# A change to a kernel

A Trainium2 kernel in Tile for eight cores. Each change is traced through the code before it is run; then its result is given, and at the end why.

## The inputs

From the reference program:

~~~python
D_MODEL = 1024
BATCH = 1
SEQ = 1024
DEPTH = 2
NSA_HEADS = 8
NSA_KV_GROUPS = 2
NSA_HPG = NSA_HEADS // NSA_KV_GROUPS
NSA_HEAD_DIM = 64
NSA_WIDTH = NSA_HEADS * NSA_HEAD_DIM
NSA_KV_WIDTH = NSA_KV_GROUPS * NSA_HEAD_DIM
NSA_N_KV = 6
CMP_BLOCK = 32
CMP_STRIDE = 16
SEL_BLOCK = 64
SEL_TOP_N = 16
WINDOW = 512
NSA_QBLOCK = 64
POOL_WINDOWS = (2, 4, 8, 16)
POOL_GROUPS = len(POOL_WINDOWS)
POOL_WIDTH = D_MODEL - NSA_WIDTH
POOL_GROUP_DIM = POOL_WIDTH // POOL_GROUPS
A_IN = NSA_WIDTH + NSA_N_KV * NSA_KV_WIDTH + 3 * NSA_HEADS + POOL_WIDTH
GLA_HEADS = 4
GLA_KEY_WIDTH = D_MODEL // 2
GLA_VAL_WIDTH = D_MODEL
GLA_DK = GLA_KEY_WIDTH // GLA_HEADS
GLA_DV = GLA_VAL_WIDTH // GLA_HEADS
GLA_GATE_RANK = 16
GLA_TAU = 16.0
GLA_CHUNK = 64
C_IN = 2 * GLA_KEY_WIDTH + 2 * GLA_VAL_WIDTH + GLA_GATE_RANK
D_FF = 4 * D_MODEL
N_EVEN = (DEPTH + 1) // 2
N_ODD = DEPTH // 2
ALPHA = (2 * DEPTH) ** 0.25
BETA = (8 * DEPTH) ** -0.25
LN_EPS = 1e-5
MASK_VALUE = -1e30
def setup_float32(seed: int = 0) -> dict:
    key = jax.random.key(0)
    ks = jax.random.split(key, 24)
    def nrm(k, shape, scale):
        return jax.random.normal(k, shape, jnp.float32) * scale
    DH = NSA_HEAD_DIM
    return {
        "x": nrm(ks[0], (BATCH, SEQ, D_MODEL), 1.0),
        "a_w_in": nrm(ks[1], (N_EVEN, D_MODEL, A_IN), D_MODEL ** -0.5),
        "a_cmp_pos": nrm(ks[2], (N_EVEN, 2, CMP_BLOCK, DH), 0.1),
        "a_cmp_w1": nrm(ks[3], (N_EVEN, 2, CMP_BLOCK * DH, DH), (CMP_BLOCK * DH) ** -0.5),
        "a_cmp_b1": nrm(ks[4], (N_EVEN, 2, DH), 0.02),
        "a_cmp_w2": nrm(ks[5], (N_EVEN, 2, DH, DH), DH ** -0.5),
        "a_pool_w": nrm(ks[6], (N_EVEN, POOL_GROUPS, POOL_GROUP_DIM, POOL_GROUP_DIM), POOL_GROUP_DIM ** -0.5),
        "a_pool_scale": 1.0 + nrm(ks[7], (N_EVEN, POOL_WIDTH), 0.1),
        "a_w_out": nrm(ks[8], (N_EVEN, D_MODEL, D_MODEL), BETA * D_MODEL ** -0.5),
        "c_w_in": nrm(ks[9], (N_ODD, D_MODEL, C_IN), D_MODEL ** -0.5),
        "c_gate_w2": nrm(ks[10], (N_ODD, GLA_GATE_RANK, GLA_KEY_WIDTH), GLA_GATE_RANK ** -0.5),
        "c_gate_b": nrm(ks[11], (N_ODD, GLA_KEY_WIDTH), 0.1),
        "c_norm_g": 1.0 + nrm(ks[12], (N_ODD, GLA_DV), 0.1),
        "c_w_out": nrm(ks[13], (N_ODD, D_MODEL, D_MODEL), BETA * D_MODEL ** -0.5),
        "ln1_g": 1.0 + nrm(ks[14], (DEPTH, D_MODEL), 0.05),
        "ln1_b": nrm(ks[15], (DEPTH, D_MODEL), 0.02),
        "ln2_g": 1.0 + nrm(ks[16], (DEPTH, D_MODEL), 0.05),
        "ln2_b": nrm(ks[17], (DEPTH, D_MODEL), 0.02),
        "mlp_w1": nrm(ks[18], (DEPTH, D_MODEL, D_FF), D_MODEL ** -0.5),
        "mlp_w2": nrm(ks[19], (DEPTH, D_FF, D_MODEL), BETA * D_FF ** -0.5),
    }
def setup_float32(seed=0):
    import zlib
    import numpy as np
    out = dict(_drawn_inputs(seed))
    spreads = {}
    factors = {'a_cmp_pos': 8.0, 'a_cmp_b1': 24.772, 'c_gate_b': 5.588, 'c_norm_g': 2.812}
    for name, (base, spread) in spreads.items():
        noise = np.random.default_rng([zlib.crc32(name.encode()), seed]).standard_normal(out[name].shape)
        drawn = base * np.exp(spread * noise) if base else spread * noise
        out[name] = __import__('jax').numpy.asarray(drawn.astype(out[name].dtype))
    for name, factor in factors.items():
        out[name] = (out[name] * factor).astype(out[name].dtype)
    return out
def setup_inputs():
    return {k: jnp.asarray(v).astype(jnp.bfloat16) for k, v in setup_float32(0).items()}
~~~

## The kernel

This version passes the check below.

~~~python
import numpy as np
import ml_dtypes
import concourse.bass as bass
from concourse import mybir
from concourse.libnrt import PhysicalAddress, get_dma_mask_from_physical, logical_to_physical_core_id
ACT = mybir.ActivationFunctionType
OP = mybir.AluOpType
AX = mybir.AxisListType
BF = mybir.dt.bfloat16
F32 = mybir.dt.float32
NEG = -1e30
ALPHA = 4.0 ** 0.25
EPS = 1e-5
NR2 = 5
POOLW = (2, 4, 8, 16)
G8 = [list(range(8))]
def input_shard_spec():
    return {
        "a_pool_w": (None, ("core_a", "core_b"), None, "hbm"),
        "a_pool_scale": (None, ("core_a", "core_b", "hbm")),
    }
def _consts():
    i = np.arange(128)
    eye = np.eye(128)
    cmask = np.where(i[None, :] <= i[:, None], 0.0, NEG)
    wmask = np.where(i[None, :] > i[:, None], 0.0, NEG)
    t = np.arange(1024)
    c = np.arange(128)
    ok = (16 * c[None, :] + 31 <= t[:, None]) & (c[None, :] < 63)
    cm = np.where(ok, 0.0, NEG)
    cmn = cm[:, :64].reshape(8, 128, 64).transpose(1, 0, 2).reshape(128, 512)
    big = np.concatenate([eye, cmask, cmask.T, wmask, wmask.T, cmn, cm.T], axis=1)
    bands = np.zeros((4, 128, 3, 128))
    for g, w in enumerate(POOLW):
        d = i[None, :] - i[:, None]
        bands[g, :, 0] = np.where((d + 128) < w, 1.0 / w, 0.0)
        inw = (d >= 0) & (d < w)
        bands[g, :, 1] = np.where(inw, 1.0 / w, 0.0) - eye
        bands[g, :, 2] = np.where(inw, 1.0 / np.minimum(i[None, :] + 1, w), 0.0) - eye
    bf = ml_dtypes.bfloat16
    same = (i[:, None] // 64) == (i[None, :] // 64)
    tri_b = np.where(same & (i[:, None] <= i[None, :]), -1.0 / 16, 0.0)
    tri_l = np.where(i[:, None] > i[None, :], -1.0 / 16, 0.0)
    caus = np.where(i[:, None] <= i[None, :], 1.0, 0.0)
    f = np.concatenate([tri_b, tri_l, caus], axis=1).astype(np.float32)
    return big.astype(bf), bands.reshape(512, 384).astype(bf), f
def kernel(tc, ins, outs):
    nc = tc.nc
    big_np, bands_np, f_np = _consts()
    big_d = nc.inline_tensor(big_np, name="cbig")
    bands_d = nc.inline_tensor(bands_np, name="cbands")
    f_d = nc.inline_tensor(f_np, name="cf32")
    pid = nc.sync.partition_id()
    V, S, T, P = nc.vector, nc.scalar, nc.tensor, nc.gpsimd
    x = ins["x"][0]
    awin = ins["a_w_in"][0]
    sync_dep = mybir.DependencyInfo(mybir.DependencyClass.Sync, mybir.DependencyReason.DATA)
    E = mybir.EngineType
    S.preload_act_table_set("natural_log_exp_and_others")
    with tc.sbuf_pool(name="ps_", bufs=1) as cst, \
            tc.sbuf_pool(name="act", bufs=1) as sb, \
            tc.sbuf_pool(name="ring", bufs=10) as ring, \
            tc.psum_pool(name="psb", bufs=4) as psb:
        psw_cm = tc.psum_pool(name="psw", bufs=2)
        psw = psw_cm.__enter__()
        def bank(dt=F32):
            if dt == BF:
                return psb.tile([128, 1024], BF, name="bank", tag="bank")
            return psb.tile([128, 512], F32, name="bank", tag="bank")
        def wide():
            return psw.tile([128, 1024], F32, name="wide", tag="wide")
        def exchange(dst, src, **kw):
            with tc.collective(replica_groups=G8, shared_outs=[dst], sems=1) as cc:
                (recv,) = cc.sems
                inc = cc.remote_dma_broadcast_einops(dst, src, remote_sem=recv, **kw)
                cc.wait_inc(recv, inc, acquire=[dst])
                return cc.last_trigger
        asb_cm = tc.sbuf_pool(name="asb", bufs=1)
        asb = asb_cm.__enter__()
        wr = awin.rearrange("(k p) c -> p k c", p=128)
        wkv = asb.tile([128, 8, 768], BF, name="wkv")
        wq = asb.tile([128, 8, 512], BF, name="wq")
        wgu = asb.tile([128, 8, 536], BF, name="wgu")
        msk = asb.tile([128, 2176], BF, name="msk")
        nc.sync.dma_start(out=wkv[:, :, 0:384], in_=wr[:, :, 512:896])
        nc.sync.dma_start(out=msk[:, 0:640], in_=big_d[:, 0:640])
        xown = cst.tile([128, 1024], BF, name="xown")
        nc.sync.dma_start(out=xown[:], in_=x[bass.ds(pid * 128, 128), :])
        nc.sync.dma_start(out=wkv[:, :, 384:768], in_=wr[:, :, 896:1280])
        nc.sync.dma_start(out=wq[:], in_=wr[:, :, 0:512])
        nc.sync.dma_start(out=wgu[:, :, 0:280], in_=wr[:, :, 1280:1560])
        nc.sync.dma_start(out=wgu[:, :, 280:536], in_=wr[:, :, 1560:1816])
        wb = asb.tile([128, 32, 128], BF, name="wb")
        P.memset(wb[0:64, :, 64:128], 0.0)
        P.memset(wb[64:128, :, 0:64], 0.0)
        for j in range(2):
            js = slice(j * 64, (j + 1) * 64)
            nc.sync.dma_start(out=wb[js, :, js], in_=ins["a_cmp_w1"][0, j].rearrange("(s d) o -> d s o", d=64))
        big = cst.tile([128, 128], BF, name="big")
        eye = big[:]
        cmask = msk[:, 128:256]
        cmaskT = msk[:, 256:384]
        wmask = msk[:, 384:512]
        wmaskT = msk[:, 512:640]
        cmn = msk[:, 640:1152].rearrange("p (i c) -> p i c", i=8)
        cmt = msk[:, 1152:2176]
        V.tensor_copy(big[:], msk[:, 0:128])
        vt = cst.tile([68, 128], BF, name="vt")
        V.memset(vt[:], 0.0)
        pos = asb.tile([32, 2, 64], BF, name="pos")
        nc.sync.dma_start(out=pos[:], in_=ins["a_cmp_pos"][0].rearrange("j s d -> s j d"))
        bsc = asb.tile([128, 2], BF, name="bsc")
        nc.sync.dma_start(out=bsc[:, 0:1], in_=ins["a_cmp_b1"][0].rearrange("j (o e) -> (j o) e", e=1))
        nc.sync.dma_start(out=bsc[64:128, 1:2], in_=ins["a_pool_scale"][0].rearrange("(o e) -> o e", e=1))
        cw2 = asb.tile([128, 128], BF, name="cw2")
        P.memset(cw2[:], 0.0)
        bands = asb.tile([128, 3, 128], BF, name="bands")
        pw = asb.tile([128, 128], BF, name="pw")
        P.memset(pw[:, 0:64], 0.0)
        fc = cst.tile([128, 384], F32, name="fc")
        cwa = cst.tile([128, 8, 16], BF, name="cwa")
        cwin = ins["c_w_in"][0].rearrange("(k p) c -> p k c", p=128)
        gw2 = cst.tile([128, 512], BF, name="gw2")
        P.memset(gw2[:], 0.0)
        def second_loads():
            res = [
                nc.sync.dma_start(out=bands[:].rearrange("p a b -> p (a b)"),
                                  in_=bands_d[bass.ds(pid // 2 * 128, 128), :]),
                nc.sync.dma_start(out=pw[:, 64:128], in_=ins["a_pool_w"][0, 0]),
            ]
            for j in range(2):
                js = slice(j * 64, (j + 1) * 64)
                res.append(nc.sync.dma_start(out=cw2[js, js], in_=ins["a_cmp_w2"][0, j]))
            res.append(nc.sync.dma_start(out=msk[:, 640:2176], in_=big_d[:, 640:2176]))
            for i in res:
                tc.add_manual_dep(i.ins, trig.ins.name, sync_dep, reason="exchange first")
        def late_loads():
            for n, nm in enumerate(("ln1_g", "ln1_b", "ln2_g", "ln2_b")):
                nc.sync.dma_start(out=vt[n * 16:(n + 1) * 16, :],
                                  in_=ins[nm][:, :].rearrange("i (k p) -> (i k) p", p=128))
            nc.sync.dma_start(out=vt[66:68, :],
                              in_=ins["c_norm_g"][:, :].rearrange("a (k p) -> (a k) p", p=128))
            nc.sync.dma_start(out=fc[:], in_=f_d[:, :])
            nc.sync.dma_start(out=cwa[:], in_=cwin[:, :, 3072:3088])
            nc.sync.dma_start(out=gw2[0:16, :], in_=ins["c_gate_w2"][0])
            nc.sync.dma_start(out=gw2[16:17, :], in_=ins["c_gate_b"][:, :])
        epst = cst.tile([128, 2], F32, name="epst")
        V.memset(epst[:, 0:1], EPS / ALPHA ** 2)
        V.memset(epst[:, 1:2], EPS)
        F = 776
        snd = asb.tile([128, 8, F], BF, name="snd")
        rcv = asb.tile([128, 8, F], BF, name="rcv")
        P.memset(snd[64:128, :, 0:256], 1.0)
        P.memset(snd[64:128, :, 384:512], 0.0)
        P.memset(snd[:, :, 576:577], 1.0)
        P.memset(snd[:, :, 641:642], 1.0)
        P.memset(snd[:, :, 773:776], 0.0)
        xoT = asb.tile([128, 8, 128], BF, name="xoT")
        for n in range(2):
            xps = bank(BF)
            for k in range(4):
                T.transpose(xps[:, k * 128:(k + 1) * 128], xown[:, n * 512 + k * 128:n * 512 + (k + 1) * 128], eye)
            (V.tensor_copy if n else S.copy)(xoT[:, n * 4:n * 4 + 4, :],
                                             xps[:, 0:512].rearrange("p (k t) -> p k t", k=4))
        def projT(w, cols):
            p = bank()
            for m, c0 in enumerate(cols):
                for k in range(8):
                    T.matmul(p[:, m * 128:(m + 1) * 128], w[:, k, c0:c0 + 128], xoT[:, k, :],
                             start=(k == 0), stop=(k == 7))
            return p
        def dup(eng, out, src, shape):
            src = src.unsqueeze(1).to_broadcast(shape)
            (eng.copy if eng is S else eng.tensor_copy)(out, src)
        for cols, places, eng in (((0, 128), ((0, 256), (64, 256)), S), ((256, 512), ((0, 0), (0, 128)), V)):
            kvp = projT(wkv, cols)
            for m, (lo, c0) in enumerate(places):
                for g in range(2):
                    dup(eng, snd[lo:lo + 64, g * 4:g * 4 + 4, c0:c0 + 128],
                        kvp[g * 64:(g + 1) * 64, m * 128:(m + 1) * 128], [64, 4, 128])
        vp = bank()
        for m, c0 in enumerate((384, 640)):
            for k in range(8):
                T.matmul(vp[:, m * 128:(m + 1) * 128], xoT[:, k, :], wkv[:, k, c0:c0 + 128],
                         start=(k == 0), stop=(k == 7))
        for m, c0 in enumerate((512, 577)):
            for g in range(2):
                dup(S, snd[:, g * 4:g * 4 + 4, c0:c0 + 64],
                    vp[:, m * 128 + g * 64:m * 128 + g * 64 + 64], [128, 4, 64])
        qp = projT(wq, (0, 128, 256, 384))
        q4 = qp[:].rearrange("p (m t) -> p m t", m=4)
        V.tensor_scalar(snd[0:64, 0:8:2, 384:512], q4[0:64], 0.125, None, op0=OP.mult)
        V.tensor_scalar(snd[0:64, 1:8:2, 384:512], q4[64:128], 0.125, None, op0=OP.mult)
        for n in range(2):
            upj = bank()
            c0, w = (0, 280) if n == 0 else (280, 256)
            for k in range(8):
                T.matmul(upj[:, 0:w], xoT[:, k, :], wgu[:, k, c0:c0 + w], start=(k == 0), stop=(k == 7))
            if n == 0:
                S.copy(snd[:, :, 770:773], upj[:, 0:24].rearrange("p (s e) -> p s e", s=8))
            u4 = upj[:, w - 256:w].rearrange("p (g c) -> p g c", g=2)
            (V.tensor_copy if n else S.copy)(
                snd[:, n * 4:n * 4 + 4, 642:770].rearrange("p (g e) c -> p g e c", g=2),
                u4.unsqueeze(2).to_broadcast([128, 2, 2, 128]))
        trig = exchange(rcv[:], snd[:], rearrange="R p S f -> S p R f")
        rd = []
        gate = [trig, 3]
        def rdma(dst, src):
            i = nc.sync.dma_start(out=dst, in_=src)
            n = len(rd)
            if gate[1] > 0:
                gate[1] -= 1
                tc.add_manual_dep(i.ins, gate[0].ins.name, sync_dep, reason="exchange first")
            if n >= 3:
                tc.add_manual_dep(i.ins, rd[n - 3].ins.name, sync_dep, reason="few loads in flight")
            rd.append(i)
        second_loads()
        pools = [ring] * 10
        taken = [0]
        def slot():
            p = pools[taken[0] % len(pools)]
            taken[0] += 1
            return p.tile([128, 4096], BF, name="rw", tag="rw")
        def rload(k, src):
            t = slot()
            v = t[:].rearrange("p (k c) -> p k c", k=k)
            for n in range(2):
                ks = slice(n * k // 2, (n + 1) * k // 2)
                rdma(v[:, ks], src[:, ks])
            return v
        aw = ins["a_w_out"][0]
        def load_wo():
            res = []
            for n in range(2):
                cs = slice(n * 512, (n + 1) * 512)
                v = slot()[:].rearrange("p (k c) -> p k c", k=8)
                rdma(v[0:64], aw[0:512, cs].rearrange("(r p) c -> p r c", p=64))
                rdma(v[64:128], aw[512:1024, cs].rearrange("(r p) c -> p r c", p=64))
                res.append(v)
            return res
        def load_mlp(l, cs):
            w1 = ins["mlp_w1"][l].rearrange("(k p) c -> p k c", p=128)
            w2 = ins["mlp_w2"][l].rearrange("(m k p) c -> m p k c", p=128, k=4)
            res = []
            for c in cs:
                a = rload(8, w1[:, :, c * 512:(c + 1) * 512])
                b = rload(4, w2[c])
                res.append((a, b))
            return res
        def load_cw(n):
            return rload(8, cwin[:, :, n * 512:(n + 1) * 512])
        wo = load_wo()
        mlp0 = load_mlp(0, range(1))
        late_loads()
        mlp0 += load_mlp(0, range(1, 2))
        posT = asb.tile([128, 32], BF, name="posT")
        bias1 = asb.tile([128, 1], F32, name="bias1")
        psc = asb.tile([128, 1], F32, name="psc")
        pps = bank(BF)
        T.transpose(pps[:, 0:32], pos[:].rearrange("s j d -> s (j d)"), eye[0:32, 0:32])
        V.tensor_copy(posT[:], pps[:, 0:32])
        cp2 = bank()
        for s in range(32):
            T.matmul(cp2[:, 0:1], wb[:, s, :], posT[:, s:s + 1], start=(s == 0), stop=(s == 31))
        V.tensor_tensor(bias1[:], cp2[:, 0:1], bsc[:, 0:1], op=OP.add)
        V.tensor_scalar(psc[64:128], bsc[64:128, 1:2], 1.0 / ALPHA, None, op0=OP.mult)
        vT = cst.tile([128, 68], F32, name="vT")
        vTa = cst.tile([128, 68], F32, name="vTa")
        def vectors():
            vps = bank(BF)
            T.transpose(vps[:, 0:68], vt[:], eye[0:68, 0:68])
            V.tensor_copy(vT[:], vps[:, 0:68])
            V.tensor_scalar(vTa[:], vT[:], 1.0 / ALPHA, None, op0=OP.mult)
        qd = asb.tile([128, 3, 8, 128], BF, name="qd")
        nm = asb.tile([128, 3, 8], F32, name="nm")
        def row_max(i):
            qz = rcv[:, i, 384:512]
            groups = [(0, 1)] if i < 4 else [(0,), (1,)]
            for bs in groups:
                sn = wide()
                for n, b in enumerate(bs):
                    j0 = 0 if b == 0 else max(0, i - 4)
                    nt = i - j0 + 1
                    for t0 in range(0, nt, 4):
                        t1 = min(nt, t0 + 4)
                        far = b == 1 and t0 == 0 and i >= 4
                        o = sn[:, n * 512 + t0 * 128:n * 512 + t1 * 128]
                        T.matmul(o, qz, rcv[:, j0 + t0:j0 + t1, b * 128:b * 128 + 128],
                                 start=True, stop=not (far or t1 == nt))
                        if far:
                            T.matmul(o[:, 0:128], eye, wmask, start=False, stop=True)
                        if t1 == nt:
                            T.matmul(o[:, (t1 - t0 - 1) * 128:(t1 - t0) * 128], eye, cmask, start=False, stop=True)
                if len(bs) == 2:
                    V.tensor_reduce(nm[:, 0:2, i], sn[:].rearrange("p (b c) -> p b c", b=2)[:, :, 0:nt * 128],
                                    axis=AX.X, op=OP.max, negate=True)
                else:
                    V.tensor_reduce(nm[:, bs[0], i:i + 1], sn[:, 0:nt * 128], axis=AX.X, op=OP.max, negate=True)
                yield
        def max_diag(g, engines):
            cs = slice(g * 2, g * 2 + 2)
            for h in range(2):
                hs = slice(h * 64, h * 64 + 64)
                engines[h].tensor_tensor(
                    qd[64:128, 0:2, cs, hs], eye[hs, hs].unsqueeze(1).unsqueeze(1).to_broadcast([64, 2, 2, 64]),
                    nm[hs, 0:2, cs].unsqueeze(3).to_broadcast([64, 2, 2, 64]), op=OP.mult)
        def max_cmp_diag():
            for h in range(2):
                hs = slice(h * 64, h * 64 + 64)
                (P if h else V).tensor_tensor(qd[64:128, 2, :, hs], eye[hs, hs].unsqueeze(1).to_broadcast([64, 8, 64]),
                                nm[hs, 2, :].unsqueeze(2).to_broadcast([64, 8, 64]), op=OP.mult)
        gates = asb.tile([128, 8, 3], F32, name="gates")
        gel = asb.tile([128, 128], BF, name="gel")
        P.memset(gel[:], 0.0)
        kC = asb.tile([128, 128], BF, name="kC")
        P.memset(kC[64:128, :], 1.0)
        vc = asb.tile([128, 65], BF, name="vc")
        P.memset(vc[:, 64:65], 1.0)
        h1 = asb.tile([128, 64], F32, name="h1")
        h2 = asb.tile([128, 64], F32, name="h2")
        def gate_values():
            P.tensor_scalar(gates[:], rcv[:, :, 770:773], -1.0, 40.0, op0=OP.mult, op1=OP.min)
            for func, kw in ((ACT.Exp, {}), (ACT.Ln, {"bias": 1.0}), (ACT.Exp, {"scale": -1.0})):
                S.activation(gates[:], gates[:], func, **kw)
        def compress():
            cp = bank()
            for s in range(32):
                cb_ = (s // 16) * 64
                T.matmul(cp[:, cb_:cb_ + 64], wb[:, s, :], rcv[:, :, 256 + s % 16:384:16], start=(s % 16 == 0),
                         stop=(s % 16 == 15))
            hv, h2v = h1[:, 0:63], h2[:, 0:63]
            V.tensor_scalar(hv, cp[:, 0:63], bias1[:], None, op0=OP.add)
            V.tensor_tensor(hv, hv, cp[:, 65:128], op=OP.add)
            P.tensor_tensor(h2v, hv, hv, op=OP.mult)
            P.tensor_scalar(h2v, h2v, 0.044715, 1.0, op0=OP.mult, op1=OP.add)
            P.tensor_tensor(h2v, h2v, hv, op=OP.mult)
            P.tensor_scalar(h2v, h2v, -2 * 0.7978845608028654, 40.0, op0=OP.mult, op1=OP.min)
            yield
            for func, kw in ((ACT.Exp, {}), (ACT.Ln, {"bias": 1.0}), (ACT.Exp, {"scale": -1.0})):
                S.activation(h2v, h2v, func, **kw)
            yield
            P.tensor_tensor(gel[:, 0:63], h2v, hv, op=OP.mult)
            yield
            kcp = bank()
            T.matmul(kcp[:, 0:128], cw2[:], gel[:], start=True, stop=True)
            S.copy(kC[0:64, :], kcp[0:64, 0:128])
            T.matmul(kcp[:, 128:192], gel[:], cw2[:, 64:128], start=True, stop=True)
            S.copy(vc[:, 0:64], kcp[:, 128:192])
            yield
        feat = asb.tile([128, 8, 128], BF, name="feat")
        featf = feat[:].rearrange("p s t -> p (s t)")
        rT = asb.tile([128, 1024], BF, name="rT")
        def pooled(n):
            p = bank()
            for tt in range(4):
                t = n * 4 + tt
                o = p[:, tt * 128:(tt + 1) * 128]
                if t > 0:
                    T.matmul(o, rcv[:, t - 1, 642:770], bands[:, 0, :], start=True, stop=False)
                T.matmul(o, rcv[:, t, 642:770], bands[:, 2 if t == 0 else 1, :], start=(t == 0), stop=True)
            S.copy(rT[:, n * 512:(n + 1) * 512], p[:])
        def pooled_out(n):
            py = bank()
            T.matmul(py[:], pw[:], rT[:, n * 512:(n + 1) * 512], start=True, stop=True)
            S.mul(featf[64:128, n * 512:(n + 1) * 512], py[64:128, :], psc[64:128])
        def cmp_max():
            sc = bank()
            for i in range(8):
                o = sc[:, i * 64:(i + 1) * 64]
                T.matmul(o, rcv[:, i, 384:512], kC[:, 0:64], start=True, stop=False)
                T.matmul(o, eye, cmn[:, i, :], start=False, stop=True)
            V.tensor_reduce(nm[:, 2, :], sc[:].rearrange("p (i c) -> p i c", i=8), axis=AX.X, op=OP.max, negate=True)
            V.tensor_scalar(nm[:, 2, :], nm[:, 2, :], 1e29, None, op0=OP.min)
            max_cmp_diag()
        ob = asb.tile([128, 8, 128], BF, name="ob")
        P.memset(ob[:, :, 64:128], 0.0)
        pts = {}
        def scores(g):
            i0, i1 = 2 * g, 2 * g + 1
            big_, small = [], []
            for j in range(0, i1 + 1):
                ii = [i for i in (i0, i1) if j <= i]
                (big_ if len(ii) == 2 else small).append((0, j, ii))
            for j in range(max(0, i0 - 4), i1 + 1):
                ii = [i for i in (i0, i1) if j <= i <= j + 4]
                (big_ if len(ii) == 2 else small).append((1, j, ii))
            todo = big_ + small
            while todo:
                unit, n = [], 0
                while todo and n + 128 * len(todo[0][2]) <= 512:
                    p = todo.pop(0)
                    unit.append((p, n))
                    n += 128 * len(p[2])
                st = bank()
                for (b, j, ii), o0 in unit:
                    o = st[:, o0:o0 + 128 * len(ii)]
                    qs = qd[:, b, ii[0]:ii[-1] + 1, :]
                    diag = ii[0] == j
                    far = b == 1 and ii[-1] == j + 4
                    T.matmul(o, rcv[:, j, b * 128:b * 128 + 128], qs, start=True, stop=not (diag or far))
                    if diag:
                        T.matmul(o[:, 0:128], eye, cmaskT, start=False, stop=True)
                    if far:
                        T.matmul(o[:, -128:], eye, wmaskT, start=False, stop=True)
                pt = asb.tile([128, 512], BF, name="pt", tag="pt", bufs=16)
                S.activation(pt[:, 0:n], st[:, 0:n], ACT.Exp)
                for (b, j, ii), o0 in unit:
                    for m, i in enumerate(ii):
                        pts[(b, j, i)] = pt[:, o0 + m * 128:o0 + m * 128 + 128]
                yield
        def cmp_scores():
            for c in range(2):
                st = bank()
                T.matmul(st[:], kC[:], qd[:, 2, c * 4:c * 4 + 4, :], start=True, stop=False)
                T.matmul(st[:], eye, cmt[:, c * 512:c * 512 + 512], start=False, stop=True)
                pt = asb.tile([128, 512], BF, name="ptc%d" % c)
                S.activation(pt[:], st[:], ACT.Exp)
                for m in range(4):
                    pts[(2, 0, c * 4 + m)] = pt[:, m * 128:(m + 1) * 128]
                yield
        def values(g):
            op_ = bank()
            o4 = op_[:, 0:390].rearrange("p (b i e) -> p b i e", b=3, i=2)
            for m in range(2):
                i = 2 * g + m
                T.matmul(o4[:, 0, m, :], pts[(2, 0, i)], vc[:], start=True, stop=True)
                for b in range(2):
                    js = list(range(0 if b == 0 else max(0, i - 4), i + 1))
                    v0 = 512 + 65 * b
                    for j in js:
                        T.matmul(o4[:, b + 1, m, :], pts[(b, j, i)], rcv[:, j, v0:v0 + 65],
                                 start=(j == js[0]), stop=(j == js[-1]))
            co = asb.tile([128, 3, 2], F32, name="co", bufs=2)
            V.tensor_scalar(co[:], o4[:, :, :, 64], 1e-30, None, op0=OP.max)
            V.reciprocal(co[:], co[:])
            V.tensor_tensor(co[:], co[:], gates[:, 2 * g:2 * g + 2, :].rearrange("p i e -> p e i"), op=OP.mult)
            tm = asb.tile([128, 3, 2, 64], F32, name="tm", bufs=2)
            V.tensor_tensor(tm[:], o4[:, :, :, 0:64], co[:].unsqueeze(3).to_broadcast([128, 3, 2, 64]), op=OP.mult)
            V.tensor_tensor(tm[:, 0], tm[:, 0], tm[:, 1], op=OP.add)
            V.tensor_tensor(ob[:, 2 * g:2 * g + 2, 0:64], tm[:, 0], tm[:, 2], op=OP.add)
        def flip(g):
            ops = bank(BF)
            for m in range(2):
                T.transpose(ops[:, m * 128:(m + 1) * 128], ob[:, 2 * g + m, :], eye)
            S.mul(featf[0:64, g * 256:g * 256 + 256], ops[0:64, 0:256], 1.0 / ALPHA)
        with tc.manual_schedule(engines={E.PE, E.Activation, E.DVE, E.Pool}):
            V.tensor_copy(qd[0:64, 0], rcv[0:64, :, 384:512])
            S.copy(qd[0:64, 1], rcv[0:64, :, 384:512])
            cmpr = compress()
            rm = {i: row_max(i) for i in range(8)}
            next(rm[7])
            next(cmpr)
            next(rm[7])
            pooled(0)
            pooled(1)
            next(rm[6])
            next(rm[6])
            pooled_out(0)
            pooled_out(1)
            S.copy(qd[0:64, 2], rcv[0:64, :, 384:512])
            next(cmpr)
            max_diag(3, (V, P))
            next(rm[5])
            next(rm[5])
            next(cmpr)
            sc = {g_: scores(g_) for g_ in range(4)}
            def take(g_, n=1):
                for _ in range(n):
                    next(sc[g_], None)
            take(3, 2)
            next(rm[4])
            next(cmpr)
            take(3)
            next(rm[4])
            max_diag(2, (V, P))
            take(3)
            cmp_max()
            take(3)
            next(rm[3])
            take(3, 3)
            next(rm[2])
            max_diag(1, (V, P))
            take(2, 2)
            next(rm[1])
            take(2)
            next(rm[0])
            max_diag(0, (V, P))
            gate_values()
            take(2, 9)
            for _ in cmp_scores():
                pass
            take(1, 2)
            values(3)
            take(1, 9)
            values(2)
            take(0, 9)
            flip(3)
            values(1)
            values(0)
            flip(2)
            flip(1)
            flip(0)
        vectors()
        fr = sb.tile([128, 8, 128], BF, name="fr")
        gate[:] = [exchange(fr[:], feat[:], rearrange="R p S t -> S p R t"), 3]
        mlp0 += load_mlp(0, range(2, 4))
        psw_cm.__exit__(None, None, None)
        psx_cm = tc.psum_pool(name="psx", bufs=4)
        psx = psx_cm.__enter__()
        def pair():
            return [psx.tile([128, 512], F32, name="half", tag="half") for _ in range(2)]
        def layer_norm_stats(y):
            st6 = sb.tile([128, 2, 6], F32, name="st6", bufs=2)
            for n in range(2):
                V.bn_stats(st6[:, n, :], y[n][:])
            mv = sb.tile([128, 2], F32, name="mv", bufs=2)
            V.bn_aggr(mv[:], st6[:].rearrange("p a b -> p (a b)"))
            rstd = sb.tile([128, 1], F32, name="rstd", bufs=2)
            S.activation(rstd[:], mv[:, 1:2], ACT.Ln, bias=epst[:, 0:1])
            S.activation(rstd[:], rstd[:], ACT.Exp, scale=-0.5)
            nmu = sb.tile([128, 1], F32, name="nmu", bufs=2)
            V.tensor_scalar(nmu[:], mv[:, 0:1], -1.0, None, op0=OP.mult)
            nmr = sb.tile([128, 1], F32, name="nmr", bufs=2)
            S.mul(nmr[:], nmu[:], rstd[:])
            return rstd, nmr, mv
        def norm_T(y, gcol, bcol, name):
            rstd, nmr, mv = layer_norm_stats(y)
            xh = [sb.tile([128, 512], BF, name="xh%d" % n, bufs=2) for n in range(2)]
            S.activation(xh[0][:], y[0][:], ACT.Identity, bias=nmr[:], scale=rstd[:])
            V.tensor_scalar(xh[1][:], y[1][:], mv[:, 0:1], rstd[:], op0=OP.subtract, op1=OP.mult)
            xn = sb.tile([128, 8, 128], BF, name="xn", bufs=2)
            for n in range(2):
                p = bank(BF)
                for k in range(4):
                    T.transpose(p[:, k * 128:(k + 1) * 128], xh[n][:, k * 128:(k + 1) * 128], eye)
                for kk in range(4):
                    k = n * 4 + kk
                    src = p[:, kk * 128:(kk + 1) * 128]
                    if n == 0:
                        S.activation(xn[:, k, :], src, ACT.Identity,
                                     bias=vT[:, bcol + k:bcol + k + 1], scale=vT[:, gcol + k:gcol + k + 1])
                    else:
                        V.tensor_scalar(xn[:, k, :], src, vT[:, gcol + k:gcol + k + 1],
                                        vT[:, bcol + k:bcol + k + 1], op0=OP.mult, op1=OP.add)
            return xn
        def res_T(y, xn):
            for k in range(8):
                T.matmul(y[k // 4][:, k % 4 * 128:k % 4 * 128 + 128], xn[:, k, :], eye, start=(k % 4 == 0), stop=False)
        def mlp(xn, w):
            y = pair()
            hs = {}
            def up(c):
                p = bank()
                if c == 0:
                    for n, k in enumerate((0, 4, 1, 5, 2, 6, 3, 7)):
                        for m in range(4):
                            T.matmul(p[:, m * 128:(m + 1) * 128], w[c][0][:, k, m * 128:(m + 1) * 128], xn[:, k, :],
                                     start=(n == 0 and m == 0), stop=(n == 7 and m == 3))
                else:
                    for m in range(4):
                        for k in range(8):
                            T.matmul(p[:, m * 128:(m + 1) * 128], w[c][0][:, k, m * 128:(m + 1) * 128], xn[:, k, :],
                                     start=(k == 0), stop=(k == 7))
                rl = sb.tile([128, 512], BF, name="rl", bufs=2)
                S.activation(rl[:], p[:], ACT.Relu, scale=ALPHA ** -0.5)
                h = sb.tile([128, 4, 128], BF, name="h", bufs=3)
                V.tensor_tensor(h[:].rearrange("p a b -> p (a b)"), rl[:], rl[:], op=OP.mult)
                hs[c] = h
            def down(c):
                for n in range(2):
                    for k in range(4):
                        T.matmul(y[n][:], hs[c][:, k, :], w[c][1][:, k, n * 512:(n + 1) * 512],
                                 start=False, stop=(c == 7 and k == 3))
            up(0)
            res_T(y, xn)
            for c in range(1, 8):
                up(c)
                down(c - 1)
            down(7)
            return y
        y = pair()
        for n in range(2):
            cs = slice(n * 512, (n + 1) * 512)
            T.matmul(y[n][:], eye, xown[:, cs], start=True, stop=False)
            for k in range(8):
                T.matmul(y[n][:], fr[:, k, :], wo[n][:, k, :], start=False, stop=(k == 7))
        asb_cm.__exit__(None, None, None)
        ring2_cm = tc.sbuf_pool(name="ring2", bufs=NR2)
        ring2 = ring2_cm.__enter__()
        pools = [ring2] * NR2 + [ring] * 10
        taken[0] = 0
        mlp0 += load_mlp(0, range(4, 8))
        ck = load_cw(1)
        cv = [load_cw(2), load_cw(3)]
        cq = load_cw(0)
        cr = [load_cw(4), load_cw(5)]
        cwo_src = ins["c_w_out"][0].rearrange("(k p) c -> p k c", p=128)
        cwo = [rload(8, cwo_src[:, :, n * 512:(n + 1) * 512]) for n in range(2)]
        mlp1 = []
        x1 = norm_T(y, 0, 16, "x1")
        y = mlp(x1, mlp0)
        x2 = norm_T(y, 32, 48, "x2")
        with tc.sbuf_pool(name="csb", bufs=1) as cb, \
                tc.manual_schedule(engines={E.PE, E.Activation, E.DVE, E.Pool}):
            def proj_N(w, out, ks=range(8)):
                for k in ks:
                    T.matmul(out, x2[:, k, :], w(k), start=(k == 0), stop=(k == 7))
            def proj_T(w, out):
                for h in range(4):
                    for k in range(8):
                        T.matmul(out[:, h * 128:(h + 1) * 128], w[:, k, h * 128:(h + 1) * 128], x2[:, k, :],
                                 start=(k == 0), stop=(k == 7))
            ap_ = bank()
            proj_N(lambda k: cwa[:, k, :], ap_[:, 0:16])
            an = cb.tile([128, 128], BF, name="an")
            P.memset(an[:], 0.0)
            P.memset(an[:, 16:17], 1.0)
            V.tensor_copy(an[:, 0:16], ap_[:, 0:16])
            kp = bank()
            proj_N(lambda k: ck[:, k, :], kp[:], range(4))
            atr = bank(BF)
            T.transpose(atr[:, 0:128], an[:], eye)
            aT = cb.tile([128, 128], BF, name="aT")
            V.tensor_copy(aT[:], atr[:, 0:128])
            proj_N(lambda k: ck[:, k, :], kp[:], range(4, 8))
            z = bank()
            T.matmul(z[:], aT[:], gw2[:], start=True, stop=True)
            za = cb.tile([128, 512], F32, name="za")
            S.activation(za[:], z[:], ACT.Abs)
            S.activation(za[:], za[:], ACT.Exp, scale=-1.0)
            S.activation(za[:], za[:], ACT.Ln, bias=1.0)
            zm = cb.tile([128, 512], F32, name="zm")
            V.tensor_scalar(zm[:], z[:], -1.0, 0.0, op0=OP.mult, op1=OP.max)
            V.tensor_tensor(zm[:], zm[:], za[:], op=OP.add)
            vps = pair()
            vb = [cb.tile([128, 512], BF, name="vb%d" % n) for n in range(2)]
            for n in range(2):
                proj_N(lambda k: cv[n][:, k, :], vps[n][:])
            e3p = bank()
            T.matmul(e3p[:], fc[:, 128:256], zm[:], start=True, stop=True)
            bp = bank()
            for h in range(4):
                T.matmul(bp[:, h * 128:(h + 1) * 128], zm[:, h * 128:(h + 1) * 128], fc[:, 0:128], start=True, stop=True)
            S.copy(vb[0][:], vps[0][:])
            V.tensor_copy(vb[1][:], vps[1][:])
            e3 = cb.tile([128, 512], F32, name="e3")
            S.activation(e3[:], e3p[:], ACT.Exp)
            khat = cb.tile([128, 512], BF, name="khat")
            V.tensor_tensor(khat[:], kp[:], e3[:], op=OP.mult)
            e1 = cb.tile([128, 4, 128], F32, name="e1")
            e2 = cb.tile([128, 4, 128], F32, name="e2")
            bp4 = bp[:].rearrange("p (h t) -> p h t", h=4)
            S.activation(e1[:], bp4, ACT.Exp)
            up_ = pair()
            for h in range(4):
                T.matmul(up_[h // 2][:, h % 2 * 256:h % 2 * 256 + 256], khat[:, h * 128:(h + 1) * 128],
                         vb[h // 2][:, h % 2 * 256:h % 2 * 256 + 256], start=True, stop=True)
            us = cb.tile([128, 8, 132], BF, name="us")
            P.memset(us[:, :, 130:132], 0.0)
            dd = cb.tile([128, 4], F32, name="dd")
            V.tensor_tensor(dd[:], e1[:, :, 63], e1[:, :, 127], op=OP.mult)
            dd2 = dd[:].unsqueeze(2).to_broadcast([128, 4, 2])
            ush = us[:].rearrange("p (h e) f -> p h e f", h=4)
            V.tensor_copy(ush[:, :, :, 128], dd2)
            V.tensor_tensor(ush[:, :, :, 129], dd2, ush[:, :, :, 128], op=OP.subtract)
            S.copy(us[:, 0:4, 0:128], up_[0][:].rearrange("p (s e) -> p s e", s=4))
            V.tensor_copy(us[:, 4:8, 0:128], up_[1][:].rearrange("p (s e) -> p s e", s=4))
            e1c = cb.tile([128, 4, 128], F32, name="e1c")
            e2c = cb.tile([128, 4, 128], F32, name="e2c")
            last = e1[:, :, 63:64].to_broadcast([128, 4, 64])
            ur = cb.tile([128, 8, 132], BF, name="ur")
            trg = exchange(ur[:], us[:], rearrange="R p S f -> S p R f")
            gate[:] = [trg, 3]
            mlp1 += load_mlp(1, range(1))
            S.activation(e2[:], bp4, ACT.Exp, scale=-1.0)
            P.tensor_tensor(e2c[:, :, 0:64], e2[:, :, 0:64], last, op=OP.mult)
            P.tensor_copy(e2c[:, :, 64:128], e2[:, :, 64:128])
            P.tensor_tensor(e1c[:, :, 64:128], e1[:, :, 64:128], last, op=OP.mult)
            P.tensor_copy(e1c[:, :, 0:64], e1[:, :, 0:64])
            qk = 128.0 ** -0.5
            rps = pair()
            proj_N(lambda k: cr[0][:, k, :], rps[0][:])
            ktp = bank()
            proj_T(ck, ktp)
            kk = cb.tile([128, 4, 192], BF, name="kk")
            kt4 = ktp[:].rearrange("p (h t) -> p h t", h=4)
            sr = [cb.tile([128, 512], F32, name="sr%d" % n) for n in range(2)]
            srb = [cb.tile([128, 512], BF, name="srb%d" % n) for n in range(2)]
            def gate_exp(n):
                V.tensor_scalar(sr[n][:], rps[n][:], -1.0, 40.0, op0=OP.mult, op1=OP.min)
                S.activation(sr[n][:], sr[n][:], ACT.Exp)
                S.activation(sr[n][:], sr[n][:], ACT.Ln, bias=1.0)
                S.activation(sr[n][:], sr[n][:], ACT.Exp, scale=-1.0)
            def gate_mul(n):
                V.tensor_tensor(srb[n][:], rps[n][:], sr[n][:], op=OP.mult)
            gate_exp(0)
            V.tensor_tensor(kk[:, :, 64:192], kt4, e2c[:], op=OP.mult)
            V.tensor_tensor(kk[:, :, 0:64], kt4[:, :, 0:64], e2[:, :, 0:64], op=OP.mult)
            qtp = bank()
            proj_T(cq, qtp)
            proj_N(lambda k: cr[1][:, k, :], rps[1][:])
            dr = cb.tile([128, 8], F32, name="dr")
            V.tensor_tensor(dr[:], ur[:, :, 128], ur[:, :, 129], op=OP.add)
            pf = cb.tile([128, 8, 128], BF, name="pf")
            P.memset(pf[:, 0, :], 0.0)
            S.copy(pf[:, 1, :], ur[:, 0, 0:128])
            run = ur[:, 0, 0:128]
            for r in range(1, 7):
                nxt = cb.tile([128, 128], F32, name="nxt", bufs=7) if r < 6 else pf[:, 7, :]
                V.scalar_tensor_tensor(nxt[:], run, dr[:, r:r + 1], ur[:, r, 0:128], op0=OP.mult, op1=OP.add)
                if r < 6:
                    S.copy(pf[:, r + 1, :], nxt[:])
                    run = nxt[:]
            st_ = cb.tile([128, 8, 128], BF, name="st_")
            trg = exchange(st_[:], pf[:], rearrange="R p S f -> S p R f")
            gate[:] = [trg, 3]
            mlp1 += load_mlp(1, range(1, 8))
            stf = st_[:].rearrange("p s f -> p (s f)")
            qq = cb.tile([128, 4, 192], BF, name="qq")
            qt4 = qtp[:].rearrange("p (h t) -> p h t", h=4)
            V.scalar_tensor_tensor(qq[:, :, 0:128], qt4, qk, e1c[:], op0=OP.mult, op1=OP.mult)
            V.scalar_tensor_tensor(qq[:, :, 128:192], qt4[:, :, 64:128], qk, e1[:, :, 64:128], op0=OP.mult, op1=OP.mult)
            atp = bank()
            at4 = atp[:].rearrange("p (h t) -> p h t", h=4)
            for h in range(4):
                T.matmul(at4[:, h, 0:64], kk[:, h, 0:128], qq[:, h, 0:64], start=True, stop=True)
                T.matmul(at4[:, h, 64:128], kk[:, h, 64:192], qq[:, h, 128:192], start=True, stop=True)
            att = cb.tile([128, 4, 128], BF, name="att")
            V.tensor_tensor(att[:], at4, fc[:, 256:384].unsqueeze(1).to_broadcast([128, 4, 128]), op=OP.mult)
            gate_exp(1)
            gate_mul(0)
            gate_mul(1)
            op_ = [bank(), bank()]
            for h in range(4):
                T.matmul(op_[h // 2][:, h % 2 * 256:h % 2 * 256 + 256], att[:, h, :],
                         vb[h // 2][:, h % 2 * 256:h % 2 * 256 + 256], start=(h % 2 == 0), stop=False)
            for h in range(4):
                T.matmul(op_[h // 2][:, h % 2 * 256:h % 2 * 256 + 256], qq[:, h, 0:128],
                         stf[:, h * 256:(h + 1) * 256], start=False, stop=(h % 2 == 1))
            ss = cb.tile([128, 4], F32, name="ss")
            sq = cb.tile([128, 256], F32, name="sq", bufs=2)
            on = [cb.tile([128, 512], BF, name="on%d" % n) for n in range(2)]
            for h in range(2):
                S.activation(sq[:], op_[0][:, h * 256:(h + 1) * 256], ACT.Square, accum_out=ss[:, h:h + 1])
            V.tensor_tensor(on[1][:], op_[1][:], srb[1][:], op=OP.mult)
            V.tensor_tensor(on[0][:], op_[0][:], srb[0][:], op=OP.mult)
            for h in range(2, 4):
                S.activation(sq[:], op_[1][:, h % 2 * 256:h % 2 * 256 + 256], ACT.Square, accum_out=ss[:, h:h + 1])
            rst = cb.tile([128, 4], F32, name="rst")
            S.activation(rst[:], ss[:], ACT.Ln, bias=epst[:, 1:2], scale=1.0 / 256)
            S.activation(rst[:], rst[:], ACT.Exp, scale=-0.5)
            dg = [cb.tile([128, 128], BF, name="dg%d" % h) for h in range(4)]
            for h in range(4):
                V.tensor_scalar(dg[h][:], eye, rst[:, h:h + 1], None, op0=OP.mult)
            y = pair()
            res_T(y, x2)
            onT = cb.tile([128, 8, 128], BF, name="onT")
            for n in range(2):
                p = bank()
                for k in range(4):
                    T.matmul(p[:, k * 128:(k + 1) * 128], on[n][:, k * 128:(k + 1) * 128], dg[n * 2 + k // 2][:],
                             start=True, stop=True)
                for e in range(2):
                    src = p[:].rearrange("p (k t) -> p k t", k=4)[:, e:4:2, :]
                    if n:
                        S.mul(onT[:, 4 + e:8:2, :], src, vTa[:, 66 + e:67 + e])
                    else:
                        V.tensor_scalar(onT[:, e:4:2, :], src, vTa[:, 66 + e:67 + e], None, op0=OP.mult)
            for n in range(2):
                for k in range(8):
                    T.matmul(y[n][:], onT[:, k, :], cwo[n][:, k, :], start=False, stop=(k == 7))
        x3 = norm_T(y, 8, 24, "x3")
        with tc.sbuf_pool(name="fsb", bufs=1) as fb:
            gB = fb.tile([128, 1024], BF, name="gB")
            bB = fb.tile([128, 1024], BF, name="bB")
            nc.scalar.dma_start(out=gB[:], in_=ins["ln2_g"][1:2, :].to_broadcast([128, 1024]))
            nc.scalar.dma_start(out=bB[:], in_=ins["ln2_b"][1:2, :].to_broadcast([128, 1024]))
            oa = [fb.tile([128, 8, 512], BF, name="oa%d" % n) for n in range(2)]
            for n in range(2):
                P.memset(oa[n][:], 0.0)
            y = mlp(x3, mlp1)
            st6 = fb.tile([128, 2, 6], F32, name="st6")
            for n in range(2):
                V.bn_stats(st6[:, n, :], y[n][:])
            mv = fb.tile([128, 2], F32, name="mv")
            V.bn_aggr(mv[:], st6[:].rearrange("p a b -> p (a b)"))
            rstd = fb.tile([128, 1], F32, name="rstd")
            S.activation(rstd[:], mv[:, 1:2], ACT.Ln, bias=epst[:, 0:1])
            S.activation(rstd[:], rstd[:], ACT.Exp, scale=-0.5)
            ow = [fb.tile([128, 512], BF, name="ow%d" % n) for n in range(2)]
            for n in range(2):
                cs = slice(n * 512, (n + 1) * 512)
                of = fb.tile([128, 512], F32, name="of%d" % n)
                V.scalar_tensor_tensor(of[:], y[n][:], mv[:, 0:1], gB[:, cs], op0=OP.subtract, op1=OP.mult)
                V.scalar_tensor_tensor(ow[n][:], of[:], rstd[:], bB[:, cs], op0=OP.mult, op1=OP.add)
            with tc.collective(replica_groups=G8, shared_outs=[oa[0][:], oa[1][:]], sems=2) as cc:
                for arm in tc.SwitchCoreId([E.Pool]):
                    rank = arm.logical % 8
                    dest = logical_to_physical_core_id(arm.logical - rank, arm.node_id_4, trn_type="TRN2")
                    mask = get_dma_mask_from_physical(int(arm) % 128, dest)
                    pnc = PhysicalAddress.from_phys(dest, node_id=arm.node_id_4).pnc
                    for n in range(2):
                        cc.remote_dma(oa[n][:, rank, :], ow[n][:], remote_sem=cc.sems[n], pid=pnc,
                                      routing_id=arm.pa.rid, dma_engine_mask=mask)
                    if rank == 0:
                        inc = 0
                        for r in range(8):
                            src = logical_to_physical_core_id(arm.logical + r, arm.node_id_4, trn_type="TRN2")
                            inc += bin(get_dma_mask_from_physical(src, dest)).count("1")
                        for n in range(2):
                            cc.wait_inc(cc.sems[n], inc, acquire=[oa[n][:]])
            outv = outs[0][0].rearrange("(r p) f -> p r f", p=128)
            for n in range(2):
                cs = slice(n * 512, (n + 1) * 512)
                for q in range(2):
                    (nc.sync if q else nc.scalar).dma_start(out=outv[:, 4 * q:4 * q + 4, cs], in_=oa[n][:, 4 * q:4 * q + 4, :])
        ring2_cm.__exit__(None, None, None)
        psx_cm.__exit__(None, None, None)
~~~

## The check

Each version is built for the chip and then run in the instruction-level simulator with its race detector on. The run must end, and the outputs must be finite and agree with the reference within bounds. A version can fail by a data race, a semaphore race, a deadlock, NaN or inf, wrong values, a read of memory that it has not written, or a refusal by the build. The simulator fills memory that was never written with NaN and refuses most reads of bytes that still belong to an earlier tile. Tile gives a tile its slot at its first write; tiles of one tag take their slots in the order in which the code first writes them, while other ready work may be reordered; a deadlock over slots is found when the kernel is built.

## Change 1, to the kernel above

~~~diff
--- before.py
+++ after.py
@@ -69,6 +69,10 @@
             return psb.tile([128, 512], F32, name="bank", tag="bank")
         def wide():
             return psw.tile([128, 1024], F32, name="wide", tag="wide")
+        def warm(n):
+            junk = bank()
+            for _ in range(n):
+                T.matmul(junk[:], eye, msk[:, 128:640], start=True, stop=True)
         def exchange(dst, src, **kw):
             with tc.collective(replica_groups=G8, shared_outs=[dst], sems=1) as cc:
                 (recv,) = cc.sems
@@ -320,8 +324,8 @@
         h2 = asb.tile([128, 64], F32, name="h2")
         def gate_values():
             P.tensor_scalar(gates[:], rcv[:, :, 770:773], -1.0, 40.0, op0=OP.mult, op1=OP.min)
-            for func, kw in ((ACT.Exp, {}), (ACT.Ln, {"bias": 1.0}), (ACT.Exp, {"scale": -1.0})):
-                S.activation(gates[:], gates[:], func, **kw)
+            S.activation(gates[:], gates[:], ACT.Exp)
+            P.tensor_scalar(gates[:], gates[:], 1.0, None, op0=OP.add)
         def compress():
             cp = bank()
             for s in range(32):
@@ -340,7 +344,6 @@
                 S.activation(h2v, h2v, func, **kw)
             yield
             P.tensor_tensor(gel[:, 0:63], h2v, hv, op=OP.mult)
-            yield
             kcp = bank()
             T.matmul(kcp[:, 0:128], cw2[:], gel[:], start=True, stop=True)
             S.copy(kC[0:64, :], kcp[0:64, 0:128])
@@ -372,8 +375,10 @@
             V.tensor_reduce(nm[:, 2, :], sc[:].rearrange("p (i c) -> p i c", i=8), axis=AX.X, op=OP.max, negate=True)
             V.tensor_scalar(nm[:, 2, :], nm[:, 2, :], 1e29, None, op0=OP.min)
             max_cmp_diag()
-        ob = asb.tile([128, 8, 128], BF, name="ob")
-        P.memset(ob[:, :, 64:128], 0.0)
+        ob = [asb.tile([128, 3, 2, 128], BF, name="ob%d" % g_) for g_ in range(4)]
+        for g_ in range(4):
+            P.memset(ob[g_][:, :, :, 64:128], 0.0)
+        os_ = {}
         pts = {}
         def scores(g):
             i0, i1 = 2 * g, 2 * g + 1
@@ -430,54 +435,60 @@
                     for j in js:
                         T.matmul(o4[:, b + 1, m, :], pts[(b, j, i)], rcv[:, j, v0:v0 + 65],
                                  start=(j == js[0]), stop=(j == js[-1]))
-            co = asb.tile([128, 3, 2], F32, name="co", bufs=2)
-            V.tensor_scalar(co[:], o4[:, :, :, 64], 1e-30, None, op0=OP.max)
-            V.reciprocal(co[:], co[:])
-            V.tensor_tensor(co[:], co[:], gates[:, 2 * g:2 * g + 2, :].rearrange("p i e -> p e i"), op=OP.mult)
-            tm = asb.tile([128, 3, 2, 64], F32, name="tm", bufs=2)
-            V.tensor_tensor(tm[:], o4[:, :, :, 0:64], co[:].unsqueeze(3).to_broadcast([128, 3, 2, 64]), op=OP.mult)
-            V.tensor_tensor(tm[:, 0], tm[:, 0], tm[:, 1], op=OP.add)
-            V.tensor_tensor(ob[:, 2 * g:2 * g + 2, 0:64], tm[:, 0], tm[:, 2], op=OP.add)
+            os_[g] = o4
+        def normalize(*gs):
+            co = {}
+            for g in gs:
+                co[g] = asb.tile([128, 3, 2], F32, name="co", bufs=4)
+                V.scalar_tensor_tensor(co[g][:], os_[g][:, :, :, 64], 1e-30,
+                                       gates[:, 2 * g:2 * g + 2, :].rearrange("p i e -> p e i"), op0=OP.max, op1=OP.mult)
+            for g in gs:
+                V.reciprocal(co[g][:], co[g][:])
+            for g in gs:
+                V.tensor_tensor(ob[g][:, :, :, 0:64], os_[g][:, :, :, 0:64],
+                                co[g][:].unsqueeze(3).to_broadcast([128, 3, 2, 64]), op=OP.mult)
         def flip(g):
-            ops = bank(BF)
+            ops = bank()
             for m in range(2):
-                T.transpose(ops[:, m * 128:(m + 1) * 128], ob[:, 2 * g + m, :], eye)
+                for b in range(3):
+                    T.matmul(ops[:, m * 128:(m + 1) * 128], ob[g][:, b, m, :], eye, start=(b == 0), stop=(b == 2))
             S.mul(featf[0:64, g * 256:g * 256 + 256], ops[0:64, 0:256], 1.0 / ALPHA)
         with tc.manual_schedule(engines={E.PE, E.Activation, E.DVE, E.Pool}):
+            cmpr = compress()
+            rm = {i: row_max(i) for i in range(8)}
+            sc = {g_: scores(g_) for g_ in range(4)}
+            def take(g_, n=1):
+                for _ in range(n):
+                    next(sc[g_], None)
+            warm(9)
             V.tensor_copy(qd[0:64, 0], rcv[0:64, :, 384:512])
             S.copy(qd[0:64, 1], rcv[0:64, :, 384:512])
-            cmpr = compress()
-            rm = {i: row_max(i) for i in range(8)}
+            gate_values()
+            next(rm[7])
             next(rm[7])
             next(cmpr)
-            next(rm[7])
             pooled(0)
             pooled(1)
             next(rm[6])
             next(rm[6])
+            next(cmpr)
             pooled_out(0)
             pooled_out(1)
-            S.copy(qd[0:64, 2], rcv[0:64, :, 384:512])
-            next(cmpr)
             max_diag(3, (V, P))
             next(rm[5])
             next(rm[5])
             next(cmpr)
-            sc = {g_: scores(g_) for g_ in range(4)}
-            def take(g_, n=1):
-                for _ in range(n):
-                    next(sc[g_], None)
+            take(3, 2)
+            S.copy(qd[0:64, 2], rcv[0:64, :, 384:512])
+            next(rm[4])
             take(3, 2)
             next(rm[4])
-            next(cmpr)
-            take(3)
-            next(rm[4])
             max_diag(2, (V, P))
-            take(3)
+            take(3, 2)
             cmp_max()
             take(3)
             next(rm[3])
-            take(3, 3)
+            take(2, 2)
             next(rm[2])
             max_diag(1, (V, P))
             take(2, 2)
@@ -485,21 +496,24 @@
             take(2)
             next(rm[0])
             max_diag(0, (V, P))
-            gate_values()
             take(2, 9)
             for _ in cmp_scores():
                 pass
             take(1, 2)
             values(3)
             take(1, 9)
+            take(0, 1)
             values(2)
+            normalize(3, 2)
             take(0, 9)
+            values(1)
             flip(3)
-            values(1)
             values(0)
+            normalize(1, 0)
             flip(2)
             flip(1)
             flip(0)
+            warm(10)
         vectors()
         fr = sb.tile([128, 8, 128], BF, name="fr")
         gate[:] = [exchange(fr[:], feat[:], rearrange="R p S t -> S p R t"), 3]
~~~

### Trace

1. Hunks in order.
 - `warm(n)`: one `bank()` tile (psb, tag "bank", 4 bufs), n matmuls of `eye` against `msk[:, 128:640]`.
 - `gate_values`: Exp on ACT, then a Pool add of 1.0, in place on `gates`.
 - `compress`: the yield after `gel` goes.
 - `ob`: four tiles [128, 3, 2, 128] BF with zeroed upper columns; dict `os_`.
 - `values`: keeps `o4` in its bank. `normalize(*gs)`: `co` with bufs=4, writes `ob[g]`.
 - `flip`: six matmuls into an F32 bank instead of two transposes.
 - Schedule: generators made first, `warm(9)`, gates early, `take` and `next` counts moved, `normalize` pairs, `warm(10)`.

2. `warm`: are its operands written, and is the shape legal? `eye` is `big`, written by `V.tensor_copy(big[:], msk[:, 0:128])`. Columns 128..639 of `msk` come from the first load, `msk[:, 0:640]`. The output is 512 fp32 columns, which is one bank, and K = 128. Every matmul has start and stop, so nothing accumulates. The tile is never read. Its release depends only on its PE writes, so the bank comes back. `msk` lies in `asb`, and `warm(10)` is traced before `asb_cm.__exit__`.

3. Gates: is the algebra kept? Before, `gates` held exp(-ln(1+e)) = 1/(1+e) with e = exp(min(-g, 40)), and co = gates / max(s, 1e-30). Now `gates` = 1+e, co = max(s, 1e-30)·(1+e), then `V.reciprocal`. The result is the same quotient. Extremes: s = 0 with e = 0 gives 1e-30, reciprocal 1e30, finite; e = 2.4e17 with s near 500 gives about 1e20, finite. A query without compressed blocks has exact zeros in o4 (exp of about -9e29), so 1e30·0 = 0. All are F32. The operations run Pool, ACT, Pool on one tile, which Tile orders. `rcv[:, :, 770:773]` is acquired by the exchange.

4. `scalar_tensor_tensor` operands: in0 `os_[g][:, :, :, 64]` is [128, 3, 2] in PSUM; in1 is gates [128, 2, 3] rearranged to [128, 3, 2] in SBUF. That is one PSUM tensor input, which is what the Trainium skill's PSUM page allows a VectorE instruction. The product into `ob[g]` reads [128, 3, 2, 64] from PSUM and a broadcast `co` from SBUF, and writes bf16 to SBUF. Legal.

5. `compress` yields: now after the h2 chain, after the three activations, and after `vc`. Three `next(cmpr)` calls stand in the schedule: after rm[7], after rm[6], after rm[5]. The third writes `gel`, `kcp`, `kC`, `vc`; `cmp_max()` comes later. Does PE wait in a circle? The kcp matmul waits for Pool's `gel`; Pool's earlier items are the gate operations, the h2 chain and the Pool half of `max_diag(3)`, which needs only the DVE reduces of rm[7] and rm[6]. Their PE work is earlier. No cycle.

6. Maxima before use. rm[7] and rm[6] get two nexts each before `max_diag(3)`. rm[5] gets two, and rm[4] two around a `take(3, 2)`, before `max_diag(2)`. rm[3] and rm[2] yield once each, as i < 4, before `max_diag(1)`; the `take(2, 2)` between them uses group 2, already done. rm[1] and rm[0] precede `max_diag(0)`. The copy to `qd[0:64, 2]` precedes `cmp_max`'s diagonal and `cmp_scores`.

7. Are all `pts` keys made? scores(3): b=0 has 7 big and 1 small; b=1 has j = 3..6 big, j = 2 and 7 small. 11 big and 3 small give five units of two big, one of a big and two small, one small: 7. Takes: 2+2+2+1 = 7. Exact. scores(2): 9 big, 3 small, 6 units; 2+2+1+9 covers them. scores(1): 6 big, 2 small, 4 units; 2+9. scores(0): 2 units; 1+9. No key is missing.

8. `pt` slots, 16. Before `values(3)`: 7+6+2 = 15 live. Then two from group 1 and one from group 0 make 18. Numbers 17 and 18 need slots that `values(3)` frees, and its matmuls stand earlier on PE and read the pts themselves; `normalize` does not hold them. Closes.

9. Banks: can the held `o4` starve four slots? `values(3)` holds one. Two units of group 1 and one of group 0 follow, each freed by its Exp, then `values(2)`. If slots were strictly cyclic, `values(2)`, the fourth allocation after `values(3)`, would want the held slot, whose last reader is the `ob[3]` product, behind `co[2]`, which reads `values(2)`: a cycle. Tile, however, allocates from a free pool, and the three other slots return as soon as their Exps run, so `values(2)` takes one of those. Held: 2 of 4. `normalize(3, 2)` waits for no later instruction.

10. The second pair: `take(0, 9)` needs one bank beside those of 3 and 2, `values(1)` one more, and `flip(3)` waits for `ob[3]`, ready once normalize runs. `values(0)` and `normalize(1, 0)` follow with two held; the flips come after. No cycle. Reading a bank after more than four later allocations also appears with `kp`, read by `khat` after `bp` has been allocated.

11. `flip`: out = `ob[g][:, b, m, :]`.T @ eye, summed over b = 0..2. Groups m = 0 and m = 1 are sequential in one bank; the second start clears bits, not data, and m = 0 is already complete. Upper columns 64..127 are memset on Pool. `S.mul` reads 0:64 by 0:256. Layout equals the former transpose of the sum. Rounding now falls on three bf16 terms instead of one sum, small beside the bf16 `feat`.

12. Space: `ob` goes from 2048 to 6144 bytes, `tm` (2·1536) goes, `co` grows by two slots. Total while `asb` is open: ring 81920; `asb` about 106496 with 32-byte padding (wkv 12288, wq 8192, wgu 8576, msk 4352, wb 8192, snd and rcv 24832, pt 16384, ob 6144, qd 6144 and the rest); `ps_` about 5984; `act` about 15744. Sum 210144, against about 212,800. It fits with about 2,700 bytes left. PSUM: psb 4 plus psw 2·2 = 8 banks, unchanged.

13. Weighing: no fault was found. The riskiest new access is the delayed read of `os_[3]` in `normalize(3, 2)` with a bank held across four further allocations; the 4-buffer "bank" tag with free-pool allocation, and units freed by `S.activation(pt[:, 0:n], ...)`, closes it. A build-time slot deadlock there is the chief remaining risk, then the narrow SBUF margin. The forecast is a pass.

Verdict before the run: it passes the check (chance of passing: 80 in 100).

### Result

The version passed the check.

## Why change 1 passed

A near version read memory that it had not written, or went out of bounds:

~~~text
concourse.bass_interp.WorkerFailure: Worker process crashed during simulation: 1 (exit code 1), 2 (exit code 1), 3 (exit code 1), 4 (exit code 1), 5 (exit code 1), 6 (exit code 1), 7 (exit code 1), 8 (exit code 1)
Worker 1 raised RuntimeError: Attempt to read data for sbuf tensor kC_377 (id: 41) accessed memory that's partially uninitialized
(The other workers' errors are in this exception's `raised`, and on stderr.)
~~~

From that version to this one:

~~~diff
--- before.py
+++ after.py
@@ -345,5 +345,4 @@
             yield
             P.tensor_tensor(gel[:, 0:63], h2v, hv, op=OP.mult)
-            yield
             kcp = bank()
             T.matmul(kcp[:, 0:128], cw2[:], gel[:], start=True, stop=True)
~~~

The place where this could most easily break is the number of `next(cmpr)` calls against the yields left in `compress()`. The generator runs its code only as far as it is advanced, and the schedule now has three calls: after rm[7], after rm[6] and after rm[5].

With `yield` removed after `P.tensor_tensor(gel[:, 0:63], h2v, hv, op=OP.mult)`, three yields remain. The third call therefore traces `gel`, the `kcp` matmuls, `S.copy(kC[0:64, :], kcp[0:64, 0:128])` and the `vc` copy, all before `cmp_max()`.

The near version differs only in keeping that yield. Its third call stops after `gel`, no fourth call exists, and the copy into `kC[0:64, :]` is never issued. Only `P.memset(kC[64:128, :], 1.0)` has written the tile, which fits "partially uninitialized" for `kC_377`. The reader is likely `cmp_max`'s `T.matmul(o, rcv[:, i, 384:512], kC[:, 0:64], start=True, stop=False)`, the first in the printed order; the message names no instruction.

The rule comes from the code (Python generators) and from the checker's refusal of unwritten bytes. The held `o4` banks built and ran too.

On a chip. No chip run of this version is shown, and a pass in the simulator leaves that open.

The trace in hindsight. The forecast was right. Step 5 decided it: three yields, three `next(cmpr)` calls, the third reaching `kC` and `vc` before `cmp_max()`.

Step 10 is false in "more than four later allocations": `khat` reads `kp` after exactly four later `bank()` tiles (`atr`, `z`, `e3p`, `bp`), the same count as for `os_[3]`. Step 12's figures hold: in `sb`, fr 2048, st6 128 (48 bytes padded to 64, twice), mv 64, rstd 64, nmr and nmu 128, xh 4096, xn 4096, rl 2048 and h 3072 sum to 15744 with 32-byte padding.

Step 9 rested on free-pool reuse rather than strict rotation, and step 13 on the same. The pass settles that this program's slots do not deadlock, and that the space suffices. Step 13 ranked the held banks as riskiest, while the near version broke at step 5's place.

To carry over. When a change removes or moves yields in a generator that issues instructions, count the `next` calls against the remaining yields and confirm that the segment writing each tile is reached before its first reader.
